# A change to a kernel

A Trainium2 kernel in raw Bass. Each change is traced through the code before it is run; then its result is given, and at the end why.

## The inputs

From the reference program:

~~~python
D_MODEL = 1024
BATCH = 1
SEQ = 1024
DEPTH = 1
CTX_LEN = 256
GRID_W = 64
N_MOD = 6
EPS = 1e-6
GLA_HEADS = 4
GLA_DK = 64
GLA_DV = 128
GLA_LR = 16
GLA_TAU = 16.0
GLA_CHUNK = 64
ML_HEADS = 4
ML_DH = 128
ML_CHUNK = 64
CONV_K = 3
N_GROUPS = 4
EXP_PER_GROUP = 8
N_EXPERTS = N_GROUPS * EXP_PER_GROUP
TOP_K = 2
D_EXPERT = 512
MOE_BLOCK = 128
GLA_QK_W = GLA_HEADS * GLA_DK
GLA_V_W = GLA_HEADS * GLA_DV
ML_W = ML_HEADS * ML_DH
MIX_W = GLA_V_W + ML_W
IN_SPLITS = (GLA_QK_W, GLA_QK_W, GLA_V_W, GLA_V_W, 2 * GLA_LR, 2 * ML_W, ML_W, ML_W, 2 * ML_HEADS, 2 * ML_HEADS)
IN_W = sum(IN_SPLITS)
MIX_WIDTH = 512
N_BRANCH = 4
MLA_HEADS = 8
QK_NOPE = 64
QK_ROPE = 32
V_HEAD = 64
Q_LORA = 384
KV_LORA = 256
ROPE_THETA = 10000.0
Q_BLOCK = 128
POOL_WINDOWS = (2, 4, 8, 16)
POOL_GROUP = MIX_WIDTH // 4
SSD_HEADS = 8
SSD_HEADDIM = 64
SSD_GROUPS = 2
SSD_STATE = 64
SSD_CHUNK = 128
CONV_WIDTH = 4
SSD_XBC = SSD_HEADS * SSD_HEADDIM + 2 * SSD_GROUPS * SSD_STATE
LRU_BLOCKS = 8
def setup_inputs(seed=0):
    out = dict(first_inputs(seed))
    for name, value in second_inputs(seed + 1).items():
        if name != "x":
            out[name + "_2"] = value
    return out
def setup_inputs(seed=0):
    import zlib
    import numpy as np
    out = dict(_drawn_inputs(seed))
    spreads = {}
    factors = {'ml_conv_b': 8.0,
     'ml_i_b': 8.0,
     'ml_norm_g': 3.014,
     'router_group_b': 3.49,
     'router_expert_b': 4.253,
     'q_norm_2': 8.0,
     'kv_norm_2': 8.0,
     'ssd_conv_b_2': 48.168,
     'ssd_d_2': 39.336,
     'lru_conv_b_2': 12.986,
     'lru_b_a_2': 200.0,
     'lru_b_i_2': 64.0,
     'g_ple_2': 200.0,
     'pool_scale_2': 5.961,
     'ssd_dt_bias_2': 64.0,
     'ssd_a_log_2': 8.0,
     'ssd_norm_2': 8.0,
     'lru_w_a_2': 2.925,
     'g_mlp_2': 3.628}
    for name, (base, spread) in spreads.items():
        noise = np.random.default_rng([zlib.crc32(name.encode()), seed]).standard_normal(out[name].shape)
        drawn = base * np.exp(spread * noise) if base else spread * noise
        out[name] = __import__('jax').numpy.asarray(drawn.astype(out[name].dtype))
    for name, factor in factors.items():
        out[name] = (out[name] * factor).astype(out[name].dtype)
    return out
~~~

## The kernel

This version passes the check below. Parts that the changes do not touch are left out, as marked.

~~~python
import math
from contextlib import ExitStack
import numpy as np
import concourse.bass as bass
from concourse import mybir
F32 = mybir.dt.float32
I32 = mybir.dt.int32
F32R = mybir.dt.float32r
U32 = mybir.dt.uint32
ALU = mybir.AluOpType
ACT = mybir.ActivationFunctionType
AX = mybir.AxisListType
P = 128
D = 1024
KD = D // P
# ... lines 16 to 28 left out
class Stage:
# ... lines 30 to 38 left out
    def sb(self, name, shape, dt=F32):
        return self.stack.enter_context(self.nc.sbuf_tensor(f"{self.name}_{name}", shape, dt, align_bytes=self.align if dt == F32R else 32))
    def ps(self, name, shape=(P, BANK)):
        return self.stack.enter_context(self.nc.psum_tensor(f"{self.name}_{name}", list(shape), F32))
    def sem(self, name):
        self.used.append(self.nc.alloc_semaphore(f"{self.name}_{name}"))
        return self.used[-1]
    def sems(self, name, n):
        return [self.sem(f"{name}{i}") for i in range(n)]
class Steps:
    def __init__(self, eng, sem, n=0):
        self.eng, self.sem, self.n = eng, sem, n
    def then(self, ins):
        ins.then_inc(self.sem, 1)
        self.n = self.n + 1
        self.eng.wait_ge(self.sem, self.n)
def chunks_of(total, step=BANK):
    return [(a, min(step, total - a)) for a in range(0, total, step)]
def load(nc, name, pairs):
    with Stage(nc, name) as s:
        loaded = s.sem("loaded")
        with nc.Block() as block:
            @block.sync
            def _(sp):
                for dst, src in pairs:
                    sp.dma_start(dst, src).then_inc(loaded, 16)
                sp.wait_ge(loaded, 16 * len(pairs))
# ... lines 66 to 69 left out
class Weights:
    def __init__(self, nc, s, w, size, turns):
# ... lines 72 to 75 left out
        self.one, self.filled = s.sb("one", [P, 1]), s.sem("filled")
        self.w_in, self.rounded, self.split, self.used = s.sems("w_in", 2), s.sem("rounded"), s.sems("split", 2), s.sems("used", 2)
    def load(self, sp):
        with sp.Fori(0, self.turns // 2) as i:
            for j in range(2):
                sp.wait_ge(self.split[j], i)
                sp.dma_start(self.raw[j][:], self.w[i * 2 + j]).then_inc(self.w_in[j], 16)
# ... lines 83 to 102 left out
class Head:
# ... lines 104 to 107 left out
    def __init__(self, nc, s, q, A, C, hh, hl, banks, diag):
        self.nc, self.A, self.C, self.h, self.mod = nc, A, C, (hh, hl), C["mod"]
# ... lines 110 to 116 left out
        self.x_in, self.w_in = s.sems("h_x_in", 3), s.sems("h_w_in", self.RING)
        (self.c_in, self.silu, self.used, self.squared, self.gathered, self.summed, self.meant, self.rooted, self.inverted, self.spread, self.scaled, self.own, self.made,
         self.made_too, self.high, self.low, self.diagonal) = (s.sem("h_" + n) for n in (
             "c_in", "silu", "used", "squared", "gathered", "summed", "meant", "rooted", "inverted", "spread", "scaled", "own", "made", "made_too", "high", "low", "diagonal"))
        self.moved, self.turned = s.sem("h_moved"), s.sem("h_turned")
    def load(self, sp, between):
        sp.dma_start(self.cs[:], self.A["c2"]).then_inc(self.c_in, 16)
        sp.dma_start(self.bias[:], self.A["ada_b"]).then_inc(self.c_in, 16)
        sp.dma_start(self.gain[:, 0, :], self.A["norm1_g"]).then_inc(self.c_in, 16)
        for n in range(2 * self.SLABS):
            if n >= self.RING:
                sp.wait_ge(self.used, n - self.RING + 1)
            if n == 2:
                sp.dma_start(self.x[:, :, 0:CTX], self.A["ctxT"]).then_inc(self.x_in[0], 16)
            if n == 4:
                sp.dma_start(self.x[:, :, CTX:CTX + BANK], self.A["xT"][:, :, 0:BANK]).then_inc(self.x_in[1], 16)
            if n == 5:
                sp.dma_start(self.x[:, :, CTX + BANK:TOT], self.A["xT"][:, :, BANK:2 * BANK]).then_inc(self.x_in[2], 16)
            if n == 0:
                between()
            sp.dma_start(self.w[n % self.RING][:], self.A["ada_w"][n // 2][:, n % 2 * 4 * BANK:(n % 2 + 1) * 4 * BANK]).then_inc(self.w_in[n % self.RING], 16)
# ... lines 138 to 146 left out
    def scalar(self, act):
        S = self.nc.scalar
        act.wait_ge(self.c_in, 48)
        S.activation(self.cs[:], self.cs[:], ACT.Silu).then_inc(self.silu, 1)
        def squares(i):
            a, m = self.ARRIVALS[i]
            act.wait_ge(self.x_in[i], 16)
# ... lines 154 to 215 left out
    def vector(self, dve):
        V, st = self.nc.vector, Steps(dve, self.own)
# ... lines 218 to 275 left out
        self.over(dve)
    def ready(self, pe, i, k):
        pe.wait_ge(self.low, KD * i + k + 1)
    def over(self, eng):
        eng.wait_ge(self.low, 3 * KD)
class Inputs:
    def __init__(self, nc, s, A, R, hh, hl, banks):
        self.nc, self.A, self.R, self.h, self.banks = nc, A, R, (hh, hl), banks
# ... lines 284 to 288 left out
        self.filled, self.begun, self.taken, self.rounded, self.turned, self.placed = (
            s.sem("z_" + n) for n in ("filled", "begun", "taken", "rounded", "turned", "placed"))
# ... lines 291 to 295 left out
        self.modulated, self.reduced, self.biased = s.sem("z_modulated"), s.sem("z_reduced"), s.sem("z_biased")
# ... lines 297 to 303 left out
    def load(self, sp, n):
        if n >= 2:
            sp.wait_ge(self.split[n % 2], n // 2)
        sp.dma_start(self.raw[n % 2][:], self.A["w_in_s"][n]).then_inc(self.w_in[n % 2], 16)
# ... lines 308 to 312 left out
    def load_rest(self, sp, x):
# ... lines 314 to 328 left out
        else:
            self.mem.emb.load(sp, i, self.spares[b][:]).then_inc(self.rest_in[b], 16)
# ... lines 331 to 392 left out
        n, a, m, last = self.pieces[i]
# ... lines 394 to 397 left out
    def take(self, act, count, to=None):
        S = self.nc.scalar
# ... lines 400 to 422 left out
        n, a, m, last = self.pieces[i]
# ... lines 424 to 432 left out
        n, a, m, last = self.pieces[self.rows[x]]
# ... lines 434 to 437 left out
class Embedding:
    UNITS = 2 * KD
    def __init__(self, nc, s, A, R, Z, hs, mem):
        self.nc, self.A, self.R, self.Z = nc, A, R, Z
        self.high, self.low = ([hs[:, x, k, 0:D] for k in range(4)] for x in range(2))
        self.rounded, self.split, self.made, self.taken = (s.sem("e_" + n) for n in ("rounded", "split", "made", "taken"))
        self.stored = s.sems("e_stored", 3)
        self.multiplied = self.moved = 0
    def load(self, sp, i, raw):
        A = self.A
        if i < 2:
            return sp.dma_start(raw, A["pT"][:, i, :])
        return sp.dma_start(raw.rearrange("p (n c) -> p n c", n=4), A["w_ple"][4 * (i - 2):4 * (i - 1), :, D:D + 2 * P].rearrange("n p c -> p n c"))
# ... lines 451 to 488 left out
    def over(self, eng):
        for j in range(3):
            eng.wait_ge(self.stored[j], 16 * len(range(j, self.UNITS, 3)))
class GridConv:
    TILES, QUERIES, ROWS = 8, 4, SEQ // GRID_W
    def __init__(self, nc, s, q, A, R, w, b):
        self.nc, self.A, self.R, self.w, self.b = nc, A, R, w, b
# ... lines 496 to 498 left out
        self.consts, self.zeroed, self.summed, self.own, self.gated, self.stored = (
            s.sem("c_" + n) for n in ("consts", "zeroed", "summed", "own", "gated", "stored"))
        self.steps = 0
    def load(self, sp):
        for dst, src in ((self.w, "conv_w"), (self.b, "conv_b")):
            sp.dma_start(dst[:], self.A[src]).then_inc(self.consts, 16)
# ... lines 505 to 517 left out
        V, j, rows = self.nc.vector, n % 2, self.ROWS
        st = Steps(dve, self.own, self.steps)
# ... lines 520 to 541 left out
class Linear:
# ... lines 543 to 546 left out
    def __init__(self, nc, s, q, A, R, Z, pa, pk, pst, C, constants):
        self.nc, self.A, self.R, self.Z, self.pa, self.pk, self.pst, self.C = nc, A, R, Z, pa, pk, pst, C
# ... lines 549 to 558 left out
        (self.got, self.spilled, self.summed, self.exped, self.own, self.att_done, self.kt_done, self.masked, self.kt_taken, self.mid_done, self.o_done, self.stepped,
         self.o_taken, self.o_stored, self.ready, self.stated) = (s.sem("g_" + n) for n in (
# ... lines 561 to 571 left out
    def load(self, sp):
        for dst, src in ((self.up[:], self.A["gla_up_w"]), (self.upb[:], self.A["gla_up_b"])):
            sp.dma_start(dst, src).then_inc(self.got, 16)
        self.conv.load(sp)
# ... lines 576 to 580 left out
        V, st = self.nc.vector, Steps(dve, self.own)
# ... lines 582 to 621 left out
        S, u = self.nc.scalar, self.u
# ... lines 623 to 627 left out
        S, g, u, f = self.nc.scalar, self.g, self.u, self.f
# ... lines 629 to 681 left out
    def step_vector(self, dve, n, between):
        V = self.nc.vector
        st = Steps(dve, self.own, self.done + 3 * n)
# ... lines 685 to 693 left out
        between(dve)
# ... lines 695 to 722 left out
    def over(self, eng):
        eng.wait_ge(self.o_stored, 32 * NCX)
        eng.wait_ge(self.conv.stored, 16 * self.conv.TILES)
        eng.wait_ge(self.stated, NCH + 1)
class Memory:
    W = ML_D + 1
    def __init__(self, nc, s, q, A, R, Z, banks, C, earlier):
        self.nc, self.A, self.R, self.Z, self.C, self.earlier = nc, A, R, Z, C, earlier
# ... lines 731 to 746 left out
        (self.zeroed, self.got, self.exped, self.rows, self.turned, self.own, self.read, self.k_in, self.queries_in, self.start, self.o_done, self.den_read, self.stepped, self.updated) = (
            s.sem("m_" + n) for n in ("zeroed", "got", "exped", "rows", "turned", "own", "read", "k_in", "queries_in", "start", "o_done", "den_read", "stepped", "updated"))
        self.decayed, self.fourth, self.given, self.sent, self.rates = (s.sem("m_" + n) for n in ("decayed", "fourth", "given", "sent", "rates"))
        self.masked, self.inter_exped, self.arg_exped, self.qk_done, self.kt_done, self.q_in, self.weighed, self.kw_done, self.stored = (
            s.sems("m_" + n, 2) for n in ("masked", "inter_exped", "arg_exped", "qk_done", "kt_done", "q_in", "weighed", "kw_done", "stored"))
        self.early_in = s.sem("m_early_in")
        self.rows_in = [s.sems(f"m_rows_in{d}", 2) for d in range(2)]
    def gates_load(self, sp):
        self.earlier.over(sp)
# ... lines 756 to 763 left out
    def gates_vector(self, dve):
        V, st = self.nc.vector, Steps(dve, self.own)
        ig, fg, t, unit = self.ig, self.fg, self.t, self.unit
        self.earlier.over(dve)
# ... lines 768 to 796 left out
        mend, before, kd = self.mend, self.mbefore, self.kd
# ... lines 798 to 808 left out
        S = self.nc.scalar
# ... lines 810 to 818 left out
        S = self.nc.scalar
# ... lines 820 to 913 left out
        S, i = self.nc.scalar, n - NCC
# ... lines 915 to 923 left out
    def scalar(self, act, fills):
        Z = self.Z
        self.keys_scalar(act, 0)
        for n in range(NCH):
# ... lines 928 to 934 left out
            if i >= 0:
                self.store(act, n)
# ... lines 937 to 943 left out
    def store(self, act, n):
        for d in range(2):
            act.wait_ge(self.given, 3 * (n - NCC + 1))
            act.dma_start(self.R["om"][d, self.late(n, d), :], self.o[:, d].rearrange("p h e -> p (h e)")).then_inc(self.stored[d], 16)
    def vector(self, dve):
        V, H, W = self.nc.vector, ML_H, self.W
# ... lines 950 to 957 left out
        st = Steps(dve, self.own, self.steps)
# ... lines 959 to 1011 left out
    def over(self, eng):
        for d in range(2):
            eng.wait_ge(self.stored[d], 16 * NCX)
# ... lines 1015 to 1022 left out
def first_scans(nc, A, R, mod, C):
    with Stage(nc, "zs", align=P) as s:
# ... lines 1025 to 1038 left out
        with nc.Block() as block:
            @block.sync
            def _(sp):
                def first():
                    Z.load(sp, 0)
                    Z.load(sp, 1)
                head.load(sp, first)
                lin.load(sp)
                for n in range(N_Z - 2):
                    Z.load(sp, n + 2)
# ... lines 1049 to 1065 left out
                mem.over(sp)
                emb.over(sp)
# ... lines 1068 to 1104 left out
            def _(act):
# ... lines 1106 to 1132 left out
                lin.over(act)
# ... lines 1134 to 1161 left out
class Bridge:
    H, NO, NW, NB, NT, NU = 8, 4, 3, 2, 3, 2 * KD
    def __init__(self, nc, A, R, C):
        self.nc, self.A, self.R, self.C, self.mod = nc, A, R, C, C["mod"]
# ... lines 1166 to 1172 left out
    def keep(self, m):
# ... lines 1174 to 1177 left out
        self.raw_in, self.x_in, self.e_rounded = m.sems("raw_in", 3), m.sems("x_in", 2), m.sem("e_rounded")
        self.scattered = m.sem("scattered")
# ... lines 1180 to 1186 left out
    def room(self, s):
# ... lines 1188 to 1213 left out
        (self.gn_in, self.g_in, self.added, self.squared, self.reduced, self.meant, self.rooted, self.inverted, self.normed, self.turned, self.silu,
# ... lines 1215 to 1217 left out
         self.idx_out) = (s.sem(n) for n in (
             "gn_in", "g_in", "added", "squared", "reduced", "meant", "rooted", "inverted", "normed", "turned", "silu",
# ... lines 1220 to 1226 left out
    def load(self, sp):
        A, R = self.A, self.R
# ... lines 1229 to 1257 left out
        sp.dma_start(self.gain[:, 0, :], A["norm2_g"]).then_inc(self.g_in, 16)
        sp.dma_start(self.w[:], A["router_w"]).then_inc(self.g_in, 16)
        sp.dma_start(self.rb[:], A["router_b"].broadcast_to([P, NG + NE])).then_inc(self.g_in, 16)
        sp.dma_start(self.ids[:], A["expert_ids"].broadcast_to([P, NE])).then_inc(self.g_in, 16)
        sp.dma_start(self.bids[:], A["block_ids"].broadcast_to([P, NBLK + 2])).then_inc(self.g_in, 16)
# ... lines 1263 to 1291 left out
    def gpsimd(self, pool):
# ... lines 1293 to 1324 left out
        for b in range(2):
            pool.wait_ge(self.idx_out, b + 1)
            G.indirect_dma_start(out=self.rows_in[b][:], out_offset=None, in_=self.R["h2rows"],
                                 in_offset=bass.IndirectOffsetOnAxis(ap=self.idx[:, b:b + 1], axis=0)).then_inc(self.x_in[b], 16)
            self.scatter(b)
    def tensor(self, pe):
# ... lines 1331 to 1406 left out
        pe.wait_ge(self.g_in, 80)
# ... lines 1408 to 1443 left out
        S = self.nc.scalar
# ... lines 1445 to 1583 left out
    def vector(self, dve):
        V, mod, H = self.nc.vector, self.mod, self.H
        st = Steps(dve, self.own)
        heads = lambda x: x.rearrange("p (h e) -> p h e", h=H)
        def prologue():
            dve.wait_ge(self.g_in, 80)
# ... lines 1590 to 1829 left out
def experts(nc, A, R, C, B):
    U = 4 * D
    with Stage(nc, "ex") as s:
        owner, pairs, raw_in, x_in = B.owner, B.pairs, B.raw_in, B.x_in
# ... lines 1834 to 1840 left out
        px, py, pg, pu, pt = s.ps("px", [P, 2 * BANK]), s.ps("py", [P, 2 * BANK]), s.ps("pg"), s.ps("pu"), s.ps("pt")
        carry = s.sb("carry", [P, 1])
        idx_in, stored = s.sem("idx_in"), s.sems("stored", 2)
        rounded = B.e_rounded
        (carried, left, used, turned, xh_done, xl_done, silu, hid_done, h_turned, hh_done, hl_done, taken) = (s.sem(n) for n in (
# ... lines 1846 to 1848 left out
        with nc.Block() as block:
# ... lines 1850 to 1870 left out
            def _(pool):
                def gather(b, j):
# ... lines 1873 to 1876 left out
                    nc.gpsimd.indirect_dma_start(out=x[j][:], out_offset=None, in_=R["h2rows"],
                                                 in_offset=bass.IndirectOffsetOnAxis(ap=idx[j][:, 0:1], axis=0)).then_inc(x_in[j], 16)
                for c in range(2, NCX):
                    B.scatter(c)
                    if c == 2:
                        pool.wait_ge(turned, 1)
                        pool.wait_ge(x_in[0], 16)
                        nc.gpsimd.indirect_dma_start(out=x[0][:], out_offset=None, in_=R["h2rows"],
                                                     in_offset=bass.IndirectOffsetOnAxis(ap=B.idx[:, 2:3], axis=0)).then_inc(x_in[0], 16)
# ... lines 1886 to 1888 left out
                pool.wait_ge(x_in[1], 16)
                gather(3, 1)
                n = count(pool)
                with pool.Fori(1, n) as i:
                    for j in range(2):
                        b = i * 2 + j
                        pool.wait_ge(turned, b + 1)
                        pool.wait_ge(x_in[j], i * 16 + 16)
                        gather(b + 2, j)
                for j in range(2):
                    pool.wait_ge(x_in[j], n * 16 + 16)
            @block.tensor
            def _(pe):
                def rows_turned(b, i, j):
                    pe.wait_ge(x_in[j], i * 16 + 16)
# ... lines 1904 to 2018 left out
def first_block(nc, A, R, C):
    with Stage(nc, "b1") as s:
        mod = C["mod"]
        C["blanked"], C["cleared"] = s.sem("blanked"), s.sem("cleared")
        first_scans(nc, A, R, mod, C)
        with Stage(nc, "moe") as m:
            B = Bridge(nc, A, R, C)
# ... lines 2026 to 2029 left out
            with Stage(nc, "br") as s:
                B.room(s)
                with nc.Block() as block:
                    @block.sync
                    def _(sp):
                        B.load(sp)
# ... lines 2036 to 2052 left out
ROUND = 1.5 * 2.0 ** 23
U_POOL, U_XBC, U_KR, U_Z, U_CQ, U_CKV = 8, 12, 18, 19, 23, 26
N_U = 28
N_UG = N_U + 4 * KD
SH, SHD, SDN = 8, 64, 64
NCK = SEQ // P
BRANCHES = (3, 1, 2, 0)
MIXW = 512
PAD = 16
class Join:
    NR = 4
    def __init__(self, nc, s, q, A, R, C, high, rest, gains, banks):
        self.nc, self.A, self.R, self.C, self.h, self.gains = nc, A, R, C, (high, rest), gains
        self.dest, self.wt, self.mod = C["dest"], C["wt"], C["mod"]
        self.x = q.sb("x", [P, KD, SEQ])
        self.r = [[q.sb(f"r{j}{k}", [P, D]) for k in range(2)] for j in range(self.NR)]
        self.y, self.sq = ([q.sb(f"{n}{j}", [P, D]) for j in range(2)] for n in ("y", "sq"))
        self.hy = [q.sb(f"hy{j}", [P, BANK]) for j in range(4)]
        self.gf, self.gg, self.w2 = q.sb("gf", [P, KD]), q.sb("gg", [P, KD]), q.sb("w2", [P, KD, 2])
        self.v, self.v2 = q.sb("v", [P, NCX, 2]), q.sb("v2", [P, NCX, 2])
        self.pt = [banks[0:2], banks[2:4]]
        self.ps, self.pr, self.pf = banks[4], (banks[7], banks[2]), banks[0:2]
        self.got, self.x_in = s.sems("j_got", self.NR), s.sems("j_x_in", 4)
        (self.g_in, self.own, self.weighed, self.mixed, self.turned, self.added, self.squared, self.summed, self.meant, self.rooted, self.inverted, self.spread, self.scaled,
         self.h_high, self.ended, self.stored) = (s.sem("j_" + n) for n in (
             "g_in", "own", "weighed", "mixed", "turned", "added", "squared", "summed", "meant", "rooted", "inverted", "spread", "scaled", "h_high", "ended", "stored"))
        self.srow, self.rowed, self.columned = q.sb("srow", [2, BANK]), s.sem("j_rowed"), s.sem("j_columned")
        self.low_even, self.low_odd, self.g_rest = s.sem("j_low_even"), s.sem("j_low_odd"), s.sem("j_g_rest")
    def load(self, sp):
        sp.dma_start(self.gf[:], self.A["final_g"]).then_inc(self.g_in, 16)
        sp.dma_start(self.gains[:, 0, :], self.A["g_mix"]).then_inc(self.g_in, 16)
        self.residual(sp, 0)
        sp.wait_ge(self.got[0], 32)
        self.residual(sp, 1)
        sp.wait_ge(self.got[3], 32)
    def residual(self, sp, q):
        cut = slice(q * 2 * P, (q + 1) * 2 * P)
        sp.dma_start(self.x[:, :, cut], self.R["x1"].rearrange("k p t -> p k t")[:, :, cut]).then_inc(self.x_in[q], 16)
    def load_rest(self, sp):
        self.residual(sp, 2)
# ... lines 2093 to 2103 stand in the diff
        if t >= self.NR:
            pool.wait_ge(self.mixed, t - self.NR + 1)
        for k in range(2):
            self.nc.gpsimd.indirect_dma_start(out=self.r[t % self.NR][k][:], out_offset=None, in_=self.R["yrows"],
                                              in_offset=bass.IndirectOffsetOnAxis(ap=self.dest[:, t, k:k + 1], axis=0)).then_inc(self.got[t % self.NR], 16)
    def cut(self, c):
        return slice(c * BANK, (c + 1) * BANK)
    def low(self, ns, eng, c, k):
        eng.wait_ge(self.h_high, c * KD + k + 1)
        ns.tensor_tensor(self.h[1][:, k, self.cut(c)], self.hy[k % 4][:], self.h[0][:, k, self.cut(c)].bitcast(F32), ALU.subtract).then_inc(
            self.low_odd if k % 2 else self.low_even, 1)
    def gpsimd(self, pool, halve):
        for t in range(NCX):
            self.gather(pool, t)
            if t == 5:
                halve(0)
            if t == 7:
                halve(1)
        for c in range(2):
            for k in range(1, KD, 2):
                self.low(self.nc.gpsimd, pool, c, k)
    def vector(self, dve):
        V, st = self.nc.vector, Steps(dve, self.own)
        at = lambda t: slice(t * P, (t + 1) * P)
        def constants():
            dve.wait_ge(self.g_in, 32)
            st.then(V.tensor_tensor(self.gg[:], self.gf[:], self.gains[:, 0, :], ALU.mult))
            st.then(V.memset(self.w2[:], 1.0))
            st.then(V.tensor_tensor(self.w2[:, :, 1], self.gf[:], self.gf[:], ALU.mult))
        def mix(t):
            dve.wait_ge(self.got[t % self.NR], 32 * (t // self.NR + 1))
            dve.wait_ge(self.weighed, t + 1)
            V.scalar_tensor_tensor(self.y[t % 2][:], self.r[t % self.NR][1][:], self.wt[:, t, 1:2], self.y[t % 2][:], ALU.mult, ALU.add).then_inc(self.mixed, 1)
        def add(t):
            if t % 2 == 0:
                dve.wait_ge(self.x_in[t // 2], 16)
            dve.wait_ge(self.turned, t + 1)
            for k in range(KD):
                xs = self.x[:, k, at(t)]
                V.scalar_tensor_tensor(xs, self.pt[t % 2][k // 4][:, k % 4 * P:(k % 4 + 1) * P], self.mod[:, 5 * KD + k, 0:1], xs, ALU.mult, ALU.add).then_inc(self.added, 1)
# ... lines 2144 to 2197 left out
        S = self.nc.scalar
# ... lines 2199 to 2288 left out
class Projection:
    def __init__(self, nc, s, A, R, h, banks):
# ... lines 2291 to 2293 left out
        self.begun, self.taken, self.stored = s.sem("begun"), s.sem("u_taken"), s.sems("u_stored", 2)
        self.made = self.moved = self.parts = 0
    def load(self, sp, n):
        if n < N_UG:
            if n >= 2:
                sp.wait_ge(self.W.split[n % 2], n // 2)
            sp.dma_start(self.W.raw[n % 2][:], self.W.w[n]).then_inc(self.W.w_in[n % 2], 16)
# ... lines 2301 to 2312 left out
    def unit(self, pe, *ms, part=None):
# ... lines 2314 to 2318 left out
        for k in range(KD) if part is None else range(part * KD // 2, (part + 1) * KD // 2):
            for m in ms:
                n, c = divmod(m, 2)
                cut = slice(c * BANK, (c + 1) * BANK)
                if n == 0:
                    self.join.ready(pe, c, k)
# ... lines 2325 to 2350 left out
    def store(self, sp, n):
        sp.wait_ge(self.taken, 2 * n + 2)
        dst = self.R["u"][n] if n < N_U else self.R["gates"][n - N_U]
        sp.dma_start(dst, self.ob[n % 2][:]).then_inc(self.stored[n % 2], 16)
    def landed(self, eng, n):
        eng.wait_ge(self.stored[n % 2], (n // 2 + 1) * 16)
class Rope:
    def __init__(self, nc, s, A):
        self.nc, self.A = nc, A
        self.cos, self.sin, self.swap = s.sb("cos", [P, SEQ]), s.sb("sin", [P, SEQ]), s.sb("swap", [P, P])
        self.got, self.angled, self.own, self.done = s.sem("r_got"), s.sem("r_angled"), s.sem("r_own"), s.sem("r_done")
    def room(self, q):
        self.pos, self.inv = q.sb("pos", [P, SEQ], I32), q.sb("inv", [P, 1])
    def load(self, sp):
        sp.dma_start(self.pos[:], self.A["positions"].broadcast_to([P, SEQ])).then_inc(self.got, 16)
        sp.dma_start(self.inv[:], self.A["rope_inv"]).then_inc(self.got, 16)
        sp.dma_start(self.swap[:], self.A["swap"]).then_inc(self.got, 16)
    def vector(self, dve):
        V, st, cosf, sinf = self.nc.vector, Steps(dve, self.own), self.cos, self.sin
        dve.wait_ge(self.got, 48)
        st.then(V.tensor_copy(sinf[:], self.pos[:]))
        st.then(V.tensor_scalar(sinf[:], sinf[:], self.inv[:], None, ALU.mult))
        st.then(V.tensor_scalar(cosf[:], sinf[:], 1.0 / (2 * math.pi), None, ALU.mult))
        st.then(V.tensor_scalar(cosf[:], cosf[:], ROUND, None, ALU.add))
        st.then(V.tensor_scalar(cosf[:], cosf[:], ROUND, None, ALU.subtract))
        st.then(V.scalar_tensor_tensor(sinf[:], cosf[:], -TWO_PI_HI, sinf[:], ALU.mult, ALU.add))
        st.then(V.scalar_tensor_tensor(sinf[:], cosf[:], -TWO_PI_LO, sinf[:], ALU.mult, ALU.add))
        st.then(V.tensor_scalar(cosf[:], sinf[:], math.pi / 2, -2 * math.pi, ALU.is_gt, ALU.mult))
        st.then(V.scalar_tensor_tensor(cosf[:], sinf[:], math.pi / 2, cosf[:], ALU.add, ALU.add))
        st.then(V.tensor_scalar(cosf[:], cosf[:], 3.1415925, -3.1415925, ALU.min, ALU.max))
        V.tensor_scalar(sinf[:], sinf[:], 3.1415925, -3.1415925, ALU.min, ALU.max).then_inc(self.angled, 1)
    def scalar(self, act):
        act.wait_ge(self.angled, 1)
        self.nc.scalar.activation(self.cos[:], self.cos[:], ACT.Sin).then_inc(self.done, 1)
        self.nc.scalar.activation(self.sin[:], self.sin[:], ACT.Sin).then_inc(self.done, 1)
def conv_causal(V, st, out, x, w):
    st.then(V.tensor_scalar(out, x[:, 0:SEQ], w(0), None, ALU.mult))
    for i in range(1, 3):
        st.then(V.scalar_tensor_tensor(out, x[:, i:i + SEQ], w(i), out, ALU.mult, ALU.add))
    return V.scalar_tensor_tensor(out, x[:, 3:3 + SEQ], w(3), out, ALU.mult, ALU.add)
class Recurrence:
    FIRST, NEXT = 6, (4, 4, 4, 2)
    def __init__(self, nc, s, q, A, R, F, banks):
        self.nc, self.A, self.R, self.F, self.ps = nc, A, R, F, banks
        self.room, self.g = ([q.sb(f"{n}{j}", [P, w]) for j in range(4)] for n, w in (("x", PAD + SEQ), ("g", SEQ)))
        self.x = [t[:, PAD - 3:] for t in self.room]
        self.a, self.t = q.sb("a", [P, SEQ]), q.sb("t", [P, SEQ])
        self.xc, self.r, self.it = ([q.sb(f"{n}{j}", [P, SEQ]) for j in range(2)] for n in ("xc", "r", "it"))
        self.wa, self.wi, self.cw = q.sb("wa", [P, 4, P]), q.sb("wi", [P, 4, P]), q.sb("cw", [P, 4, 4])
# ... lines 2400 to 2409 stand in the diff
            self.F.landed(sp, n)
            if n % 2:
                sp.wait_ge(self.g_in, 16 * (n // 2))
                sp.dma_start(self.g[n // 2][:], self.R["u"][n]).then_inc(self.g_in, 16)
            else:
                sp.wait_ge(self.x_in, 16 * (n // 2))
                sp.dma_start(self.x[n // 2][:, 3:], self.R["u"][n]).then_inc(self.x_in, 16)
    def vector(self, dve, between):
        V, st = self.nc.vector, Steps(dve, self.own)
# ... lines 2419 to 2432 stand in the diff
        st.then(V.tensor_scalar(lam[:], lam[:], -8.0, None, ALU.mult))
        for n in range(4):
            xc, r, it = self.xc[n % 2], self.r[n % 2], self.it[n % 2]
            dve.wait_ge(self.gated, 4 * n + 4)
            V.tensor_scalar(r[:], r[:], lam[:, n:n + 1], None, ALU.mult).then_inc(self.ready, 1)
            st.then(V.tensor_tensor(xc[:], xc[:], it[:], ALU.mult))
            if n < 3:
                conv(n + 1)
            if n == 1:
                between()
            dve.wait_ge(self.act_own, 2 + 3 * n + 2)
            st.then(V.tensor_tensor(it[:], a[:], a[:], ALU.mult))
            V.scalar_tensor_tensor(it[:], it[:], 1.0, t[:], ALU.add, ALU.mult).then_inc(self.ready, 1)
            dve.wait_ge(self.act_own, 2 + 3 * n + 3)
            st.then(V.tensor_tensor(xc[:], xc[:], it[:], ALU.mult))
            st.then(V.tensor_tensor_scan(out=t[:], data0=a[:], data1=xc[:], initial=0.0, op0=ALU.mult, op1=ALU.add))
            dve.wait_ge(self.gelued, n + 1)
            V.tensor_tensor(self.g[n][:], self.g[n][:], t[:], ALU.mult).then_inc(self.done, 1)
    def tensor(self, pe):
        self.F.multiply(pe, self.FIRST)
        for n in range(4):
            pe.wait_ge(self.convd, n + 1)
            if n:
                pe.wait_ge(self.gated, 4 * n)
            for c in range(4):
                w = self.wa if c < 2 else self.wi
                self.nc.tensor.matmul(self.ps[c][:], w[:, n, :], self.xc[n % 2][:, c % 2 * BANK:(c % 2 + 1) * BANK], start=True, stop=True).then_inc(self.summed, 1)
# ... lines 2460 to 2467 stand in the diff
        for n in range(4):
            r, it = self.r[n % 2], self.it[n % 2]
            for c in range(4):
                act.wait_ge(self.summed, 4 * n + c + 1)
                dst, b = (r, self.ba) if c < 2 else (it, self.bi)
                S.activation(dst[:, c % 2 * BANK:(c % 2 + 1) * BANK], self.ps[c][:], ACT.Sigmoid, bias=b[:, n:n + 1]).then_inc(self.gated, 1)
            self.F.take(act, 1)
            act.wait_ge(self.ready, 2 * n + 1)
            S.activation(a[:], r[:], ACT.Exp).then_inc(self.act_own, 1)
            S.activation(t[:], r[:], ACT.Tanh, scale=-1.0).then_inc(self.act_own, 1)
            self.F.take(act, 1)
            if n == 1:
                between()
            act.wait_ge(self.g_in, 16 * (n + 1))
            S.activation(self.g[n][:], self.g[n][:], ACT.Gelu_apprx_tanh).then_inc(self.gelued, 1)
            act.wait_ge(self.ready, 2 * n + 2)
            S.activation(it[:], it[:], ACT.Sqrt).then_inc(self.act_own, 1)
            self.F.take(act, self.NEXT[n] - 2)
            if n:
                self.store(act, n - 1)
        self.store(act, 3)
    def store(self, act, n):
        act.wait_ge(self.done, n + 1)
        act.dma_start(self.R["y"][12 + n], self.g[n][:]).then_inc(self.stored, 16)
    def over(self, eng):
        eng.wait_ge(self.stored, 64)
class Pooling:
    def __init__(self, nc, s, q, A, R, F, banks, buf):
        self.nc, self.A, self.R, self.F, self.ps, self.buf = nc, A, R, F, banks, buf
        self.u = q.sb("u", [P, 4, PAD + SEQ])
        self.inv, self.w, self.sc = q.sb("inv", [P, 4, PAD]), q.sb("w", [P, 4, P]), q.sb("sc", [P, 4])
        self.d = [q.sb(f"d{j}", [P, SEQ]) for j in range(2)]
        self.got, self.u_in, self.pooled, self.summed, self.own, self.moved = (
            s.sem("p_" + n) for n in ("got", "u_in", "pooled", "summed", "own", "moved"))
        self.stored = s.sems("p_stored", 2)
    def constants(self, sp):
        for a, b in ((self.inv[:], self.A["pool_inv"].rearrange("(o g) t -> o g t", o=1).broadcast_to([P, 4, PAD])),
                     (self.w[:], self.A["w_pool"]), (self.sc[:], self.A["pool_scale"])):
            sp.dma_start(a, b).then_inc(self.got, 16)
    def load(self, sp, n):
        if U_POOL <= n < U_POOL + 4:
            self.F.landed(sp, n)
            sp.wait_ge(self.u_in, 16 * (n - U_POOL))
            sp.dma_start(self.u[:, n - U_POOL, PAD:], self.R["u"][n]).then_inc(self.u_in, 16)
    def vector(self, dve):
        V, st, pad = self.nc.vector, Steps(dve, self.own), PAD
# ... lines 2514 to 2546 left out
    def over(self, eng):
        for j in range(2):
            eng.wait_ge(self.stored[j], 32)
class StateSpace:
    def __init__(self, nc, s, q, A, R, F, banks, C, earlier):
        self.nc, self.A, self.R, self.F, self.ps, self.C, self.earlier = nc, A, R, F, banks, C, earlier
# ... lines 2553 to 2555 left out
        self.incl, self.al, self.bi, self.d8 = q.sb("incl", [P, P]), q.sb("al", [P, SH]), q.sb("bi", [P, SH]), q.sb("d8", [P, SH])
        self.cw, self.cb, self.gn, self.ms = q.sb("cw", [P, 6, 4]), q.sb("cb", [P, 6]), q.sb("gn", [P, 4]), q.sb("ms", [P, NCK])
# ... lines 2558 to 2562 left out
            self.xb, self.S, self.t = [f.sb(f"xb{j}", [P, SH * SHD]) for j in range(2)], f.sb("S", [P, SH * SHD]), f.sb("t", [P, SH * SHD])
            self.z = f.sb("z", [P, 4, SEQ])
        (self.got, self.x_in, self.dt_in, self.z_in, self.own, self.convd, self.silu, self.turned, self.moved, self.d_turned, self.ready, self.exped, self.summed,
         self.rowed, self.lready, self.lexped, self.masked, self.xb_done, self.y_done, self.z_silu, self.z_turned, self.gated, self.squared, self.rooted,
         self.scaled, self.o_turned, self.o_moved, self.stored, self.first, self.begun, self.y_full) = (s.sem("s_" + n) for n in (
             "got", "x_in", "dt_in", "z_in", "own", "convd", "silu", "turned", "moved", "d_turned", "ready", "exped", "summed", "rowed", "lready", "lexped",
             "masked", "xb_done", "y_done", "z_silu", "z_turned", "gated", "squared", "rooted", "scaled", "o_turned", "o_moved", "stored", "first", "begun", "y_full"))
    def load(self, sp, n):
        if n == U_XBC:
            for e in self.earlier:
                e.over(sp)
            for p_, q_ in ((self.cw[:], self.A["ssd_conv_w"]), (self.cb[:], self.A["ssd_conv_b"]), (self.gn[:], self.A["ssd_norm"]),
                           (self.al[:], self.A["ssd_a_log"].broadcast_to([P, SH])), (self.bi[:], self.A["ssd_dt_bias"].broadcast_to([P, SH])),
                           (self.d8[:], self.A["ssd_d"].broadcast_to([P, SH]))):
                sp.dma_start(p_, q_).then_inc(self.got, 16)
        if U_XBC <= n < U_XBC + 6:
            self.F.landed(sp, n)
            sp.wait_ge(self.x_in, 16 * (n - U_XBC))
            sp.dma_start(self.x[n - U_XBC][:, 3:], self.R["u"][n]).then_inc(self.x_in, 16)
        if n == U_KR:
            self.F.landed(sp, n)
            sp.dma_start(self.dtr[:], self.R["u"][n, 0:SH, :]).then_inc(self.dt_in, 16)
        if U_Z <= n < U_Z + 4:
            self.F.landed(sp, n)
            sp.wait_ge(self.convd, 6)
            sp.wait_ge(self.d_turned, 1)
            sp.dma_start(self.z[:, n - U_Z, :], self.R["u"][n]).then_inc(self.z_in, 16)
    def vector(self, dve):
        V, C = self.nc.vector, self.C
        st = Steps(dve, self.own)
        heads = lambda x: x.rearrange("p (h d) -> p h d", h=SH)
        wide = lambda x: x.unsqueeze(2).broadcast_to([P, SH, SHD])
        over = lambda x: x[:].unsqueeze(1).broadcast_to([P, NCK, SH])
        flat = lambda x: x[:].rearrange("p c h -> p (c h)")
        for e in self.earlier:
            e.over(dve)
# ... lines 2599 to 2602 left out
        for n in range(6):
            dve.wait_ge(self.x_in, 16 * (n + 1))
            conv_causal(V, st, self.xo[:, n, :], self.x[n], lambda i: self.cw[:, n, i:i + 1]).then_inc(self.convd, 1)
        dve.wait_ge(self.d_turned, 1)
        st.then(V.tensor_tensor(self.dt[:], self.ps[4][:, 0:NCK * SH].rearrange("p (c h) -> p c h", h=SH), over(self.bi), ALU.add))
# ... lines 2608 to 2610 left out
        V.scalar_tensor_tensor(self.a[:], self.dt[:], -1.0, over(self.al), ALU.mult, ALU.mult).then_inc(self.ready, 1)
# ... lines 2612 to 2656 left out
    def tensor(self, pe):
# ... lines 2658 to 2660 left out
        for e in self.earlier:
            e.over(pe)
# ... lines 2663 to 2727 left out
    def scalar(self, act):
        S, ps = self.nc.scalar, self.ps
        for e in self.earlier:
            e.over(act)
        act.wait_ge(self.got, 96)
        for n in range(6):
            self.F.take(act, 1 if n < 2 else 2)
            act.wait_ge(self.convd, n + 1)
            S.activation(self.xo[:, n, :], self.xo[:, n, :], ACT.Silu, bias=self.cb[:, n:n + 1]).then_inc(self.silu, 1)
# ... lines 2737 to 2779 left out
    def over(self, eng):
        eng.wait_ge(self.stored, 16)
class Attention:
    QB = SEQ // P
    SCALE = (NOPE + ROPE) ** -0.5
    def __init__(self, nc, s, q, A, R, F, banks, C, rope, earlier):
        self.nc, self.A, self.R, self.F, self.ps, self.C, self.rope, self.earlier = nc, A, R, F, banks, C, rope, earlier
# ... lines 2787 to 2796 left out
        (self.got, self.w_in, self.squared, self.meaned, self.meant, self.rooted, self.normed, self.own, self.q_made, self.q_done, self.swapped, self.turned_kr,
         self.rotated, self.k_made, self.k_done, self.v_made, self.v_moved, self.scored, self.maxed, self.exped, self.turned, self.moved, self.summed,
         self.taken, self.o_turned, self.o_moved, self.stored, self.zeroed) = (s.sem("a_" + n) for n in (
# ... lines 2800 to 2806 left out
        mm_, ps, C, turn, F = self.nc.tensor.matmul, self.ps, self.C, self.nc.tensor.transpose, self.F
# ... lines 2808 to 2894 left out
    def scalar(self, act):
        S, ps, F = self.nc.scalar, self.ps, self.F
        for e in self.earlier:
            e.over(act)
# ... lines 2899 to 2966 left out
    def vector(self, dve):
        V, ps, st = self.nc.vector, self.ps, Steps(dve, self.own)
        for e in self.earlier:
            e.over(dve)
# ... lines 2971 to 3026 left out
                query(h + 1)
            sm = self.sm[n % 2]
            dve.wait_ge(self.exped, n + 1)
            if b >= 4:
                st.then(V.tensor_tensor(sm[:, 0:1], sm[:, 0:1], sm[:, 1:2], ALU.add))
            st.then(V.reciprocal(sm[:, 1:2], sm[:, 0:1]))
            dve.wait_ge(self.summed, n + 1)
            p = h // 2
            if h % 2 == 0 and p >= 2:
                dve.wait_ge(self.o_turned, p - 1)
            V.tensor_scalar(self.o[p % 2][:, b, h % 2 * VH:(h % 2 + 1) * VH], ps[4][:, n % 2 * P:n % 2 * P + VH], sm[:, 1:2], None, ALU.mult).then_inc(self.taken, 1)
            if last and h + 1 < MH:
                if h % 2:
                    keys((h + 1) // 2)
                greatest(n + 1)
    def over(self, eng):
        eng.wait_ge(self.stored, 64)
def mixers(nc, A, R, C, h, gains):
    with Stage(nc, "m") as s:
        banks = [s.ps(f"b{j}") for j in range(8)]
        F, rope = Projection(nc, s, A, R, h, banks[5:8]), Rope(nc, s, A)
        with Stage(nc, "jn") as q:
            F.join = join = Join(nc, s, q, A, R, C, *h, gains, banks)
            rope.room(q)
        with Stage(nc, "lr") as q:
            lru = Recurrence(nc, s, q, A, R, F, banks)
            with Stage(nc, "po") as q2:
                pool = Pooling(nc, s, q2, A, R, F, banks, lru.room[0:2])
        with Stage(nc, "sd") as q:
            ssd = StateSpace(nc, s, q, A, R, F, banks, C, (lru, pool))
        with Stage(nc, "at") as q:
            att = Attention(nc, s, q, A, R, F, banks, C, rope, (ssd,))
        with nc.Block() as block:
            @block.sync
            def _(sp):
                join.load(sp)
                F.load(sp, 0)
                F.load(sp, 1)
                join.load_rest(sp)
# ... lines 3066 to 3078 stand in the diff
                    pool.load(sp, n)
                    ssd.load(sp, n)
                for n in range(N_UG - 2, N_UG):
                    F.landed(sp, n)
                att.over(sp)
            @block.gpsimd
            def _(pool_):
                F.fill(pool_)
                join.gpsimd(pool_, lambda n: F.halve(pool_, n))
                for n in range(2, N_UG):
                    F.halve(pool_, n)
            @block.tensor
            def _(pe):
                join.tensor(pe, lambda *ms: F.unit(pe, *ms))
                lru.tensor(pe)
                pool.tensor(pe)
                ssd.tensor(pe)
                att.tensor(pe)
                F.multiply(pe, N_UG * 2)
            @block.scalar
            def _(act):
                join.scalar(act)
                F.take(act, lru.FIRST)
                lru.scalar(act, lambda: rope.scalar(act))
                pool.scalar(act)
                ssd.scalar(act)
                att.scalar(act)
                F.take(act, N_UG * 2)
            @block.vector
            def _(dve):
                join.vector(dve)
                join.over(dve)
                lru.vector(dve, lambda: rope.vector(dve))
                pool.vector(dve)
                ssd.vector(dve)
                att.vector(dve)
                dve.wait_ge(F.taken, 2 * N_UG)
def merge(nc, A, R, high, rest):
    with Stage(nc, "me") as s:
        turns = 4 * KD // 2
# ... lines 3119 to 3124 left out
        y_in, y_high, y_low, g_in, gated, summed, weighed, added, rounded, left = (
            s.sem("y_in"), s.sem("y_high"), s.sem("y_low"), s.sems("g_in", 4), *(s.sem(n) for n in ("gated", "summed", "weighed", "added", "acc_rounded", "left")))
        total = 4 * KD
        with nc.Block() as block:
# ... lines 3129 to 3131 left out
            def _(sp):
                sp.dma_start(yr[:], y_of(BRANCHES[0])).then_inc(y_in, 16)
                for n in range(total):
# ... lines 3135 to 3141 left out
                    sp.dma_start(g[n % 4][:], R["gates"][BRANCHES[n // KD] * KD + n % KD]).then_inc(g_in[n % 4], 16)
# ... lines 3143 to 3166 left out
            def _(act):
# ... lines 3168 to 3172 left out
                for n in range(total):
                    act.wait_ge(g_in[n % 4], 16 * (n // 4 + 1))
# ... lines 3175 to 3225 left out
class Tail:
# ... lines 3227 to 3240 left out
    def __init__(self, nc, s, A, R, C, out, high, rest, gains):
        self.nc, self.A, self.R, self.C, self.out, self.h, self.gains = nc, A, R, C, out, (high, rest), gains
# ... lines 3243 to 3251 left out
        self.updates = [0]
# ... lines 3253 to 3270 left out
        self.wo_in, self.x_in, self.ff1_in, self.ff2_in, self.g_in, self.p_in = (
            s.sems(n, k) for n, k in (("wo_in", 4), ("x_in", 2), ("ff1_in", 2), ("ff2_in", 4), ("g_in", 4), ("p_in", 4)))
        self.spilled, self.kept_b11, self.kept, self.hid_in, self.x_back = (
            s.sems(n, k) for n, k in (("spilled", 2), ("kept_b11", 2), ("kept", 2), ("hid_in", self.NS), ("x_back", KD)))
        (self.wo_rounded, self.wo_split, self.wo_used, self.rounded, self.split, self.used, self.g_rounded, self.g_split, self.g_used,
# ... lines 3276 to 3278 left out
         self.updated, self.gated, self.weighed, self.told, self.final, self.stored) = (
            s.sem(n) for n in (
# ... lines 3281 to 3317 left out
    def load(self, sp):
# ... lines 3319 to 3362 left out
        for u in range(self.WO_UNITS):
# ... lines 3364 to 3366 left out
            if u == 1:
                sp.dma_start(self.x[:, :, half(0)], tiles_of(self.R["xa"], 0)).then_inc(self.x_in[0], 16)
            if u == 3:
                sp.dma_start(self.x[:, :, half(1)], tiles_of(self.R["xa"], 1)).then_inc(self.x_in[1], 16)
# ... lines 3371 to 3425 left out
        for r in range(self.GATES):
# ... lines 3427 to 3431 left out
            sp.dma_start(self.raw[:, r % 4], self.A["w_ple"][n][:, 0:D]).then_inc(self.g_in[r % 4], 16)
# ... lines 3433 to 3547 left out
    def scalar(self, act):
        S = self.nc.scalar
# ... lines 3550 to 3552 left out
        def gate_high(r):
            act.wait_ge(self.g_in[r % 4], 16 * (r // 4 + 1))
# ... lines 3555 to 3681 left out
    def vector(self, dve):
        V = self.nc.vector
# ... lines 3684 to 3827 left out
        for u in range(self.WO_UNITS):
            c, n = divmod(u, KD)
            if n == 0:
                dve.wait_ge(self.x_in[c], 16)
# ... lines 3832 to 3940 left out
def tail(nc, A, R, C, out, high, rest, gains):
    with Stage(nc, "t") as s:
        T = Tail(nc, s, A, R, C, out, high, rest, gains)
        with nc.Block() as block:
            @block.sync
            def _(sp):
                T.load(sp)
# ... lines 3948 to 3963 left out
def program(nc, A, out):
    R = {k: nc.dram_tensor(k, shape, F32, kind="Internal").ap() for k, shape in SCRATCH.items()}
    R["slots"] = nc.dram_tensor("slots", ((NBLK + 2) * SLOT, 16), I32, kind="Internal").ap()
    with Stage(nc, "all") as s:
# ... lines 3968 to 3970 left out
        load(nc, "consts", [(t[:], A[k]) for k, t in C.items()])
        C["ones"], C["mod"], C["dest"], C["wt"] = s.sb("ones", [P, P]), s.sb("mod", [P, 6 * KD, 2]), s.sb("dest", [P, NCX, 2], I32), s.sb("wt", [P, NCX, 2])
        filled = s.sem("filled")
# ... lines 3974 to 3989 left out
    A = {}
# ... lines 3991 to 4031 left out
def lay_out_second(I, A):
# ... lines 4033 to 4035 left out
    last = np.zeros((D, P), w.dtype)
    last[:, 0:SH], last[:, NOPE:NOPE + ROPE], last[:, NOPE + ROPE:] = dt, kr, kr
    lru = np.stack([tiles(lx), tiles(lg)], 1).reshape(8, P, D)
    gate = tiles(gates)
    A["w_ug"] = np.concatenate([lru, tiles(np.concatenate([po, xbc, last, z, cq, ckv], 1)), gate])
    for k in ("g_mix", "g_mlp", "g_ple", "q_norm", "kv_norm", "pool_scale", "ssd_conv_b", "ssd_norm",
              "lru_conv_b", "lru_b_a", "lru_b_i", "lru_lambda"):
        A[k] = columns(J[k][0])
# ... lines 4044 to 4066 left out
        A[k] = J[k]
    for k in ("lru_w_a", "lru_w_i"):
# ... lines 4069 to 4072 left out
        A[k] = blocks
    A["lru_conv_w"] = J["lru_conv_w"][0].reshape(4, 4, P).transpose(2, 1, 0)
# ... lines 4075 to 4085 left out
    A = {k[3:]: nc.dram_tensor(k, v.shape, mybir.dt.from_np(v.dtype), kind="ExternalInput").ap() for k, v in arrays.items()}
# ... lines 4087 to 4090 left out
~~~

## The check

Each version is built for the chip and then run in the instruction-level simulator with its race detector on. The run must end, and the outputs must be finite and agree with the reference within bounds. A version can fail by a data race, a semaphore race, a deadlock, NaN or inf, wrong values, a read of memory that it has not written, or a refusal by the build. The simulator fills memory that was never written with NaN and refuses most reads of bytes that still belong to an earlier tile.

## Change 1, to the kernel above

~~~diff
--- before.py
+++ after.py
@@ -2093,11 +2093,12 @@
         self.residual(sp, 3)
         for n, g in enumerate(("g_mlp", "g_ple", "g_final")):
             sp.dma_start(self.gains[:, 1 + n, :], self.A[g]).then_inc(self.g_rest, 16)
-    def store(self, sp):
+    def store(self, sp, between):
         for k in range(KD):
+            if k == KD // 2:
+                between()
             sp.wait_ge(self.ended, k + 1)
             sp.dma_start(self.R["xa"][k], self.x[:, k, :]).then_inc(self.stored, 16)
-        self.over(sp)
     def over(self, eng):
         eng.wait_ge(self.stored, 16 * KD)
     def gather(self, pool, t):
@@ -2400,10 +2401,12 @@
         self.cb, self.ba, self.bi, self.lam, self.sp8 = (q.sb(n, [P, 4]) for n in ("cb", "ba", "bi", "lam", "sp8"))
         (self.got, self.convd, self.summed, self.gated, self.ready, self.own, self.stored, self.done, self.act_own, self.gelued) = (
             s.sem("l_" + n) for n in ("got", "convd", "summed", "gated", "ready", "own", "stored", "done", "act_own", "gelued"))
-        self.x_in, self.g_in = s.sem("l_x_in"), s.sem("l_g_in")
+        self.x_in, self.g_in, self.filter_in = s.sem("l_x_in"), s.sem("l_g_in"), s.sem("l_filter_in")
+    def filters(self, sp):
+        for p_, q_ in ((self.cw, "lru_conv_w"), (self.cb, "lru_conv_b")):
+            sp.dma_start(p_[:], self.A[q_]).then_inc(self.filter_in, 16)
     def constants(self, sp):
-        for p_, q_ in ((self.wa, "lru_w_a"), (self.wi, "lru_w_i"), (self.cw, "lru_conv_w"), (self.cb, "lru_conv_b"), (self.ba, "lru_b_a"),
-                       (self.bi, "lru_b_i"), (self.lam, "lru_lambda")):
+        for p_, q_ in ((self.lam, "lru_lambda"), (self.wa, "lru_w_a"), (self.wi, "lru_w_i"), (self.ba, "lru_b_a"), (self.bi, "lru_b_i")):
             sp.dma_start(p_[:], self.A[q_]).then_inc(self.got, 16)
     def load(self, sp, n):
         if n < 8:
@@ -2419,14 +2422,15 @@
         a, t, lam, sp8 = self.a, self.t, self.lam, self.sp8
         for j in range(4):
             st.then(V.memset(self.room[j][:, 0:PAD], 0.0))
-        dve.wait_ge(self.got, 112)
-        st.then(V.scalar_tensor_tensor(sp8[:], lam[:], -1.0, lam[:], ALU.mult, ALU.min))
         def conv(n):
             xc = self.xc[n % 2]
             dve.wait_ge(self.x_in, 16 * (n + 1))
             st.then(conv_causal(V, st, xc[:], self.x[n], lambda i: self.cw[:, n, i:i + 1]))
             V.tensor_scalar(xc[:], xc[:], self.cb[:, n:n + 1], None, ALU.add).then_inc(self.convd, 1)
+        dve.wait_ge(self.filter_in, 32)
         conv(0)
+        dve.wait_ge(self.got, 80)
+        st.then(V.scalar_tensor_tensor(sp8[:], lam[:], -1.0, lam[:], ALU.mult, ALU.min))
         dve.wait_ge(self.act_own, 2)
         st.then(V.tensor_scalar(lam[:], lam[:], -1.0, 0.0, ALU.mult, ALU.max))
         st.then(V.tensor_tensor(lam[:], lam[:], sp8[:], ALU.add))
@@ -2460,8 +2464,8 @@
             self.F.multiply(pe, self.NEXT[n])
     def scalar(self, act, between):
         S, a, t, sp8 = self.nc.scalar, self.a, self.t, self.sp8
-        act.wait_ge(self.got, 112)
-        act.wait_ge(self.own, 5)
+        act.wait_ge(self.got, 80)
+        act.wait_ge(self.own, 9)
         S.activation(sp8[:], sp8[:], ACT.Exp).then_inc(self.act_own, 1)
         act.wait_ge(self.act_own, 1)
         S.activation(sp8[:], sp8[:], ACT.Ln, bias=1.0).then_inc(self.act_own, 1)
@@ -3066,13 +3070,18 @@
                 rope.load(sp)
                 F.load(sp, 2)
                 F.load(sp, 3)
-                join.store(sp)
+                join.store(sp, lambda: F.store(sp, 0))
+                F.store(sp, 1)
+                join.over(sp)
+                lru.filters(sp)
+                lru.load(sp, 0)
                 lru.constants(sp)
+                lru.load(sp, 1)
                 for n in range(N_UG):
                     if n >= 2:
                         F.load(sp, n + 2)
-                    F.store(sp, n)
-                    lru.load(sp, n)
+                        F.store(sp, n)
+                        lru.load(sp, n)
                     if n == U_POOL - 1:
                         sp.wait_ge(rope.angled, 1)
                         pool.constants(sp)
~~~

### Trace

1. The hunks, in order.
- `Join.store(sp, between)`: runs a callback at `k == KD // 2` (k = 4) and drops the trailing `self.over(sp)`. Touches `ended`, `j_stored`, DRAM `xa`.
- `Recurrence.__init__`, `filters`, `constants`: a new semaphore `l_filter_in`. `cw` and `cb` now count on it, and `lam, wa, wi, ba, bi` stay on `got`.
- `Recurrence.vector`: `conv(0)` moves ahead of the `got` wait, behind `filter_in` 32. The `got` wait becomes 80 and the `sp8` step follows.
- `Recurrence.scalar`: `got` 112 becomes 80, and `own` 5 becomes 9.
- The `sync` block of `mixers`: `F.store(0)` goes inside `join.store`, then `F.store(1)`, `join.over`, `filters`, `lru.load(0)`, `constants`, `lru.load(1)`. In the loop, store and load run only for n >= 2.

2. `Join.store`. For k = 0..3: wait `ended` 1..4, store. At k = 4, `F.store(sp, 0)` does `sp.wait_ge(self.taken, 2)`. Can this block for ever? `taken` comes from ScalarE, which runs `join.scalar(act)` and then `F.take(act, lru.FIRST)`, with FIRST = 6. The weight loads 0 to 3 are already issued, and the two halves for units 0 and 1 are made inside `join.gpsimd`. The printed waiter on all of `j_stored` among the compute engines is `join.over(dve)`, which follows `join.vector(dve)`, so join's own work does not need the last four stores. SP then resumes, waits `ended` 5..8, and `F.store(1)` waits `taken` 4. Takes 5 and 6 go to `ob[0]`, whose previous contents are stored by `F.store(0)`, already issued. No cycle appears in the printed lines; the body of `take` and parts of Join are left out.

3. Space reuse. Stage `lr` is opened after `jn` closes, so its tiles can lie on join's bytes. `join.over(sp)` waits for 16 * 8 = 128 and stands before `lru.filters(sp)`, the first write by SP into an `lr` tile. Dropping `self.over(sp)` from `store` is made up by that line. The new DMAs are issued behind the same wait as before, plus the `taken` 2 and 4 waits.

4. Loop of SP. `lru.load(sp, 0)`: `landed(0)` waits `stored[0]` 16, then `x_in` 0, then a DMA into `x[0][:, 3:]`, which is room columns 16 on. The DVE memset covers columns 0:16, so the two are disjoint. `lru.load(sp, 1)`: `landed(1)`, `g_in` 0, `g[0]`. Loop n = 0, 1: nothing for F or lru. n = 2: `F.load(4)`, `F.store(2)`, `lru.load(2)` waits `x_in` 16. n = 7: `g_in` 48, last lru load. n = 59: `F.load(61)` skipped by `n < N_UG`, `F.store(59)`. Each of the 60 stores is made once. `x_in` increments stay one at a time, so no shared count is ambiguous.

5. Counts. `filter_in`: 2 * 16 = 32, matches. `got`: five transfers, 80, matches in both DVE and ScalarE; each wait is for the full total. `own`: four memsets give 4. `conv_causal` calls `st.then` for w(0), for i = 1 and for i = 2, and its returned instruction is wrapped in `st.then`, so 8. The bias add goes to `convd` only. The `sp8` instruction makes 9. `act.wait_ge(self.own, 9)` is therefore exactly the `sp8` step, and the `Exp` on `sp8` reads it after the write. The following DVE writes of `lam` wait `act_own` 2, as before.

6. Data used by DVE. `conv(0)` reads `cw` and `cb` behind `filter_in` 32, and `x[0]` behind `x_in` 16 plus its own memset waits. The `lam` read is behind `got` 80. `conv(1)` runs after `got` too. ScalarE reads `ba` and `bi` after `got` 80. These close.

7. The remaining users of `got`'s data are `wa` and `wi`, read by TensorE. The printed code is:
`self.F.multiply(pe, self.FIRST)`
`pe.wait_ge(self.convd, n + 1)`
`if n: pe.wait_ge(self.gated, 4 * n)`
`self.nc.tensor.matmul(self.ps[c][:], w[:, n, :], self.xc[n % 2]...)`.
There is no `got` wait in it. Before the change, `convd` 1 came after `dve.wait_ge(self.got, 112)`, so it carried the landing of `wa` and `wi` to PE. Which event carries it now? For n = 0, `convd` 1 follows `filter_in` 32 and `x_in` 16 only. The `wa` and `wi` DMAs are issued by `lru.constants(sp)` after both of those DMAs, and `got` 80 is awaited by DVE after `conv(0)` has already raised `convd`.

8. Could another path cover n = 0? `if n` skips the `gated` wait. ScalarE waits `got` 80 in `lru.scalar`, after `F.take(act, lru.FIRST)`. If `F.multiply(pe, FIRST)` needed a ScalarE event past that point, PE would wait on ScalarE, while ScalarE's next `F.take` lies behind `summed` increments that PE raises only after `multiply`. That would deadlock in the passing kernel as well, so `multiply` cannot carry it. SP never waits on `got`, and the gpsimd block only fills, gathers, and halves weights. If `multiply` waits on one of the weight loads 0 to 3, which SP issues before `lru.constants(sp)`, that does not order `wa` or `wi`: the Trainium skill's DMA page states that completion is not FIFO per issuing engine, and that only a transfer's full semaphore count shows that it landed.

9. Is the overlap merely formal? The `wa` transfer is [128, 4, 128] fp32, 256 KiB, issued just after `x[0]`'s DMA. `conv(0)` spends five DVE passes of 1024 elements, so the data may often land first in time. Nothing orders the write against the matmul reads of `wa[:, 0, :]` (c = 0, 1) and `wi[:, 0, :]` (c = 2, 3). For n = 1 the `gated` 4 wait follows ScalarE's `got` wait, so only turn 0 is exposed.

10. Remaining places: operands are unchanged in dtype and shape, the one extra semaphore has no total that can be formed here, and there is no SBUF growth.

11. Weighing. The counts 80, 32 and 9 are right, the stores show no cycle, and the tile reuse closes at `join.over(sp)`. One fault stands: moving `conv(0)` ahead of the `got` wait removes the only edge from the `wa`/`wi` DMA writes to TensorE's first four gate matmuls. It exists on every schedule as an unordered write and read of SBUF. Unwritten bytes or NaN would need the DMA to be late, which is only possible. The forecast is a data race on `wa`, then `wi`.

Verdict before the run: it fails with a data race (chance of passing: 8 in 100).

### Result

The version failed with a data race.

~~~text
RaceCondition: Single-core race (core 0)
READ(lr_wa) without proper synchronization with prior op WRITE(lr_wa) that updates m_l_got to 32, but this READ only waited on m_l_got >= 0 since its last clear or decrement (40 increments before that are not counted). The prior op is SDMA packets on HWDGE queue of SP (qSPDynamicHW) engines 0,1,2,3,4,5,6,7,8,9,10,11,12,13,14,15 (#327 on engine 0).
Prior Instruction I-8396 :  SP DMACopy out=[dt.float32@lr_wa_set:[[512, 128], [1, 512]]] in=[dt.float32@in_lru_w_a_set:[[512, 128], [1, 512]]] queue=qSPDynamicHW mode=Copy oob_is_err=True cce_op=AluOpType.bypass single_packet=False ant_dge_precooked=True  update:S[m_l_got]+=16
Current Instruction I-9492 :  PE Matmult wait:S[m_l_convd]>=1 out=[dt.float32@m_b0_set:[[512, 128], [1, 512]]] in=[dt.float32@lr_xc0_set:[[1024, 128], [1, 512]], dt.float32@lr_wa_set:[[512, 128], [1, 128]]] start_tensor_calc=True stop_tensor_calc=True tile_size=(128, 128) tile_position=(0, 0)  update:S[m_l_summed]++1
~~~

## Trying a fix

Steps 7 and 8 found this fault. Matmult I-9492, on PE, waits only for `m_l_convd` >= 1 and reads `lr_wa`, while DMACopy I-8396 updates `m_l_got`, a semaphore that PE never waits on. PE needs the full 80, which also covers `wi`.

~~~diff
--- before.py
+++ after.py
@@ -2455,4 +2455,5 @@
     def tensor(self, pe):
         self.F.multiply(pe, self.FIRST)
+        pe.wait_ge(self.got, 80)
         for n in range(4):
             pe.wait_ge(self.convd, n + 1)
~~~

The new wait takes the full count of five transfers, 5 * 16 = 80, so both `wa` and `wi` have landed before the first gate matmul. `conv(0)` keeps its earlier place. SP issues these transfers without waiting for any PE event beyond the six units already issued, so no cycle appears. The remaining risk is a second fault hidden behind the first, in the moved stores or in left-out lines. Chance of passing: 86 in 100.

The patched version passed the check.

The run confirms that `pe.wait_ge(self.got, 80)` closes the race, in the simulator only, since the patched version was not run on a chip. It cures the fault and keeps the moved `conv(0)`. The gate matmuls now also wait for `lam`, `ba` and `bi`, which they do not read. The forecast's "any PE event beyond the six units" overlooks `sp.wait_ge(self.ended, k + 1)`, which likely rests on Join's PE work. `join.tensor` stands before the new wait in PE's program, so that work adds no cycle. The body of `multiply` is left out.

## Why change 1 failed

The rule comes from the message and the Trainium skill's DMA page: the full semaphore count of a transfer, not a part of it, shows that it has landed, and here the reader, TensorE, had no path to that count. Before the change, `dve.wait_ge(self.got, 112)` ahead of `conv(0)` gave TensorE that path for both weights. A chip has the same unordered read and could multiply by stale bytes when the DMA is late; how often is not run.

The trace in hindsight. The forecast was right. Step 7 decided it, by asking which event still carried the landing of `wa` and `wi` to TensorE. Step 8 closed the other paths, with the body of `multiply` left out, and the message's "only waited on m_l_got >= 0" settles that doubt.

Step 9 is false where it says the `wa` transfer is "issued just after `x[0]`'s DMA": `constants` issues `lam` first, which is why the message has `got` reach 32, not 16, with `wa`. Step 8 is false where it says that the gpsimd block "only fills, gathers, and halves weights": `Join.gpsimd` also calls `self.low` for the odd k, which is a `tensor_tensor` subtract behind `h_high`. None of that waits on `got`, so the finding is unaffected. Step 8's deadlock argument is also false as a general claim: `act_own` 1 and 2 come after ScalarE's `got` wait and before its first `summed` wait, so a wait on them inside `multiply` would not close that cycle. The argument alone does not rule out such a wait; the message does, since it finds no path to `got`.

Recounted and holding: `own` 4 + 4 + 1 = 9, `got` 80, `filter_in` 32, 256 KiB for `wa`. Step 2 rested on the left-out body of `take` and parts of Join. The patched version, with the same store order, passed the check, which settles that doubt for the simulator. The trace named no second fault.

To carry over. When a wait for DMA constants is moved below a producer's first signal, or split over two semaphores, list every engine that reads those constants and check that each still has a path to the full count, since a third engine may have been covered only through the signal that now fires earlier.
